# A change to a kernel

A Trainium2 kernel in Tile for eight cores. Each change is traced through the code before it is run; then its result is given, and at the end why.

## The inputs

From the reference program:

~~~python
D_MODEL = 1024
BATCH = 1
SEQ = 512
DEPTH = 1
D_MIX = D_MODEL
D_A = D_MIX // 2
A_GROUPS = 4
A_DH = D_A // A_GROUPS
A_CHUNK = 128
D_B = D_MIX - D_A
B_HEADS = 8
B_DH = D_B // B_HEADS
B_BLOCK = 256
B_TOPK = 3
B_QCHUNK = 64
D_IN_PROJ = 2 * D_A + 3 * D_B
D_PLE = 256
N_GROUPS = 4
EXP_PER_GROUP = 8
N_EXPERTS = N_GROUPS * EXP_PER_GROUP
D_FF_EXP = 256
TOP_K_EXP = 2
MOE_TCHUNK = 2048
EPS = 1e-6
NEG = -1e30
kernel_name = "hymba_gmlp_moba_hiermoe_block"
_drawn_inputs = setup_float32
def setup_float32(seed: int = 0) -> dict:
    key = jax.random.key(0)
    ks = jax.random.split(key, 24)
    f = jnp.float32
    nrm = lambda k, shape, s: jax.random.normal(k, shape, f) * s
    gain = lambda k, shape: 1.0 + 0.05 * jax.random.normal(k, shape, f)
    L = DEPTH
    return {
        "x": jax.random.normal(ks[0], (BATCH, SEQ, D_MODEL), f),
        "p": jax.random.normal(ks[1], (DEPTH, BATCH, SEQ, D_PLE), f),
        "g_mix": gain(ks[2], (L, D_MODEL)),
        "w_in": nrm(ks[3], (L, D_MODEL, D_IN_PROJ), D_MODEL ** -0.5),
        "g_v_a": gain(ks[4], (L, D_A)),
        "w_s": nrm(ks[5], (L, A_GROUPS, A_CHUNK, A_CHUNK), A_CHUNK ** -0.5),
        "b_s": 1.0 + 0.1 * jax.random.normal(ks[6], (L, A_GROUPS, A_CHUNK), f),
        "g_q": gain(ks[7], (L, B_DH)),
        "g_k": gain(ks[8], (L, B_DH)),
        "g_out_a": gain(ks[9], (L, D_A)),
        "g_out_b": gain(ks[10], (L, D_B)),
        "w_out": nrm(ks[11], (L, D_MIX, D_MODEL), D_MIX ** -0.5),
        "g_ffn": gain(ks[12], (L, D_MODEL)),
        "w_group": nrm(ks[13], (L, D_MODEL, N_GROUPS), D_MODEL ** -0.5),
        "w_expert": nrm(ks[14], (L, D_MODEL, N_EXPERTS), D_MODEL ** -0.5),
        "w_gate_e": nrm(ks[15], (L, N_EXPERTS, D_MODEL, D_FF_EXP), D_MODEL ** -0.5),
        "w_up_e": nrm(ks[16], (L, N_EXPERTS, D_MODEL, D_FF_EXP), D_MODEL ** -0.5),
        "w_down_e": nrm(ks[17], (L, N_EXPERTS, D_FF_EXP, D_MODEL), D_FF_EXP ** -0.5),
        "g_ple": gain(ks[18], (L, D_MODEL)),
        "w_ple": nrm(ks[19], (L, D_PLE, D_MODEL), D_PLE ** -0.5),
        "w_ple_gate": nrm(ks[20], (L, D_MODEL, D_MODEL), D_MODEL ** -0.5),
    }
def setup_float32(seed=0):
    import zlib
    import numpy as np
    out = dict(_drawn_inputs(seed))
    spreads = {}
    factors = {'g_ple': 8.0}
    for name, (base, spread) in spreads.items():
        noise = np.random.default_rng([zlib.crc32(name.encode()), seed]).standard_normal(out[name].shape)
        drawn = base * np.exp(spread * noise) if base else spread * noise
        out[name] = __import__('jax').numpy.asarray(drawn.astype(out[name].dtype))
    for name, factor in factors.items():
        out[name] = (out[name] * factor).astype(out[name].dtype)
    return out
def setup_inputs():
    return {k: jnp.asarray(v).astype(jnp.bfloat16) for k, v in setup_float32(0).items()}
~~~

## The kernel

This version passes the check below.

~~~python
import concourse.bass as bass
from concourse import mybir
from concourse.masks import make_identity
BF = mybir.dt.bfloat16
F32 = mybir.dt.float32
U32 = mybir.dt.uint32
I32 = mybir.dt.int32
AF = mybir.ActivationFunctionType
ALU = mybir.AluOpType
AX = mybir.AxisListType.X
ALL = ("core_a", "core_b", "hbm")
GRP = ("core_a", "core_b")
RG = [list(range(8))]
EPS = 1e-6
NEG = -1e30
def input_shard_spec():
    return {
        "p": (None, None, ALL, None),
        "g_v_a": (None, ALL),
        "w_s": (None, GRP, None, None),
        "b_s": (None, GRP, None),
    }
def kernel(tc, ins, outs):
    nc = tc.nc
    V, A, G, T, S = nc.vector, nc.scalar, nc.gpsimd, nc.tensor, nc.sync
    pid = S.partition_id()
    pidv = V.partition_id()
    order = tc.manual_schedule(engines={mybir.EngineType.PE, mybir.EngineType.Activation, mybir.EngineType.DVE})
    with tc.sbuf_pool(name="sb", bufs=1) as sb, tc.psum_pool(name="ps", bufs=1) as ps, order:
        def st(shape, dt, name, tag=None, bufs=1):
            if tag is None:
                return sb.tile(shape, dt, name=name)
            return sb.tile(shape, dt, name=name, tag=tag, bufs=bufs)
        def pt(name):
            return ps.tile([128, 1024], BF, name=name, tag="t", bufs=2)
        def pm(name):
            bank[0] = (bank[0] + 1) % 5
            return ps.tile([128, 512], F32, name=name, tag="m%d" % bank[0], bufs=1)
        def ptf(name):
            return ps.tile([128, 512], F32, name=name, tag="t", bufs=2)
        bank = [0]
        wmb = ps.tile([128, 512], F32, name="wmb", tag="wm", bufs=1)
        def warm(n):
            for _ in range(n):
                T.matmul(wmb[:], lhsT=ones[:], rhs=ones[:].unsqueeze(1).to_broadcast([128, 4, 128]), start=True, stop=True)
        ones = st([128, 128], BF, "ones")
        V.memset(ones[:], 1.0)
        g_raw = st([8, 128], BF, "g_raw")
        A.dma_start(out=g_raw[:], in_=ins["g_mix"][0].rearrange("(k p) -> k p", p=128))
        x_sb = st([128, 4, 1024], BF, "x_sb", "x8")
        xv = ins["x"][0].rearrange("(n p) d -> p n d", p=128)
        for j in range(4):
            S.dma_start(out=x_sb[:, j], in_=xv[:, j])
        w = st([128, 8, 384], BF, "w")
        W = ins["w_in"][0].rearrange("(k p) c -> p k c", p=128)
        own = pid * 64
        S.dma_start(out=w[:, :, 0:64], in_=W[:, :, bass.ds(own, 64)])
        S.dma_start(out=w[:, :, 64:128], in_=W[:, :, bass.ds(512 + own, 64)])
        S.dma_start(out=w[:, :, 128:192], in_=W[:, :, bass.ds(512 + (pid + 1 - 2 * (pid % 2)) * 64, 64)])
        for i in range(3):
            S.dma_start(out=w[:, :, 192 + i * 64:256 + i * 64], in_=W[:, :, bass.ds(1024 + 512 * i + own, 64)])
        idn = st([128, 128], BF, "idn")
        make_identity(nc, idn[:])
        r_raw = st([32, 128], BF, "r_raw")
        V.memset(r_raw[:], 0.0)
        ws_raw = st([128, 128], BF, "ws_raw")
        gv_b = st([128, 64], BF, "gv_b")
        G.dma_start(out=r_raw[24:25, 0:64], in_=ins["g_q"][0:1])
        G.dma_start(out=r_raw[25:26, 0:64], in_=ins["g_k"][0:1])
        G.dma_start(out=r_raw[26:27], in_=ins["b_s"][0])
        G.dma_start(out=ws_raw[:], in_=ins["w_s"][0, 0])
        G.dma_start(out=gv_b[:], in_=ins["g_v_a"][0:1].to_broadcast([128, 64]))
        cmask = st([128, 128], BF, "cmask")
        V.memset(cmask[:], 0.0)
        G.affine_select(out=cmask[:], in_=cmask[:], compare_op=ALU.is_ge, fill=NEG, base=0,
                        pattern=[[-1, 128]], channel_multiplier=1)
        G.dma_start(out=r_raw[0:8], in_=ins["g_ffn"][0].rearrange("(k p) -> k p", p=128))
        G.dma_start(out=r_raw[8:16], in_=ins["g_ple"][0].rearrange("(k p) -> k p", p=128))
        G.dma_start(out=r_raw[16:24, 0:64], in_=ins["g_out_a"][0].rearrange("(k p) -> k p", p=64))
        G.dma_start(out=r_raw[16:24, 64:128], in_=ins["g_out_b"][0].rearrange("(k p) -> k p", p=64))
        epst = st([128, 1], F32, "epst")
        V.memset(epst[:], EPS)
        hones = st([128, 128], BF, "hones")
        V.memset(hones[:], 0.0)
        V.memset(hones[0:64, 0:64], 1.0)
        V.memset(hones[64:128, 64:128], 1.0)
        ltri = st([128, 128], BF, "ltri")
        G.affine_select(out=ltri[:], in_=ones[:], compare_op=ALU.is_gt, fill=0.0, base=0,
                        pattern=[[1, 128]], channel_multiplier=-1)
        zer = st([128, 128], BF, "zer")
        G.memset(zer[:], 0.0)
        yTp = st([128, 8, 384], BF, "yTp")
        G.memset(yTp[:], 0.0)
        iota1 = st([128, 256], BF, "iota1")
        G.iota(iota1[:], pattern=[[1, 256]], base=1, channel_multiplier=0, allow_small_or_imprecise_dtypes=True)
        iota32 = st([64, 32], F32, "iota32")
        G.iota(iota32[:], pattern=[[1, 32]], base=0, channel_multiplier=0, allow_small_or_imprecise_dtypes=True)
        cst = st([1, 8], BF, "cst")
        G.memset(cst[:], 0.0)
        G.memset(cst[:, 4:5], -128.0)
        ni = st([1, 12], I32, "ni")
        G.memset(ni[:], 1)
        off = st([128, 4], F32, "off")
        G.memset(off[:, 0:1], 0.0)
        xe = st([128, 8, 384], BF, "xe")
        G.memset(xe[:, :, 256:384], 0.0)
        xo_raw = st([64, 1024], BF, "xo_raw")
        S.dma_start(out=xo_raw[:], in_=ins["x"][0, bass.ds(own, 64)])
        wo = st([128, 8, 1024], BF, "wo")
        S.dma_start(out=wo[0:64], in_=ins["w_out"][0, 0:512].rearrange("(r p) d -> p r d", p=64))
        S.dma_start(out=wo[64:128], in_=ins["w_out"][0, 512:1024].rearrange("(r p) d -> p r d", p=64))
        wr = st([128, 8, 40], BF, "wr")
        S.dma_start(out=wr[:, :, 0:32], in_=ins["w_expert"][0].rearrange("(k p) e -> p k e", p=128))
        for i in range(2):
            S.dma_start(out=wr[:, :, 32 + 4 * i:36 + 4 * i], in_=ins["w_group"][0].rearrange("(k p) e -> p k e", p=128))
        p_sb = st([64, 256], BF, "p_sb")
        S.dma_start(out=p_sb[:], in_=ins["p"][0, 0])
        wp = st([128, 2, 1024], BF, "wp")
        S.dma_start(out=wp[:], in_=ins["w_ple"][0].rearrange("(k p) d -> p k d", p=128))
        wg = st([128, 4, 8, 256], BF, "wg")
        wu = st([128, 4, 8, 256], BF, "wu")
        wd = st([128, 4, 2, 1024], BF, "wd")
        wpg = st([128, 8, 1024], BF, "wpg")
        slots = {"g": (wg, "w_gate_e"), "u": (wu, "w_up_e"), "d": (wd, "w_down_e")}
        def load_w(names, gate=None, gp=0):
            for nm in names.split():
                if nm[0] == "p":
                    h = int(nm[1])
                    dst = wpg[:, 4 * h:4 * h + 4]
                    src = ins["w_ple_gate"][0, 512 * h:512 * h + 512].rearrange("(k p) d -> p k d", p=128)
                else:
                    t, key = slots[nm[0]]
                    dst = t[:, int(nm[1])]
                    src = ins[key][0, bass.ds(pid + 8 * int(nm[1]), 1)].rearrange("o (k p) f -> p (o k) f", p=128)
                if gate is not None:
                    G.tensor_copy(dst[gp:gp + 1, 0, 0:1], gate)
                S.dma_start(out=dst, in_=src)
        load_w("g0 u0 d0")
        A.preload_act_table_set("natural_log_exp_and_others")
        warm(5)
        t = pt("gt")
        T.transpose(t[:, 0:8], g_raw[:], idn[0:8, 0:8])
        gmx = st([128, 8], F32, "gmx")
        V.tensor_copy(gmx[:], t[:, 0:8])
        xT = st([128, 8, 512], BF, "xT", "xT8")
        junk = st([128, 1024], BF, "junk", "junk")
        ssx = st([128, 4], F32, "ssx")
        for j in range(4):
            t = pt("xt")
            for k in range(8):
                T.transpose(t[:, k * 128:(k + 1) * 128], x_sb[:, j, k * 128:(k + 1) * 128], idn[:])
            V.tensor_tensor(xT[:, :, j * 128:(j + 1) * 128], t[:].rearrange("p (k q) -> p k q", k=8),
                            gmx[:].unsqueeze(2).to_broadcast([128, 8, 128]), op=ALU.mult)
            A.activation(junk[:], x_sb[:, j], AF.Square, accum_out=ssx[:, j:j + 1])
            warm(1)
        rsx = st([128, 4], F32, "rsx")
        lnx = st([128, 4], F32, "lnx")
        A.activation(lnx[:], ssx[:], AF.Ln, bias=epst[:, 0:1], scale=1.0 / 1024)
        A.activation(rsx[:], lnx[:], AF.Exp, scale=-0.5)
        A.preload_act_table(AF.Gelu_apprx_tanh)
        ga = st([128, 4, 192], BF, "ga")
        qkv = st([128, 4, 3, 64], BF, "qkv")
        for i in range(4):
            a = pm("pa")
            for k in range(8):
                T.matmul(a[:, 0:192], lhsT=xT[:, k, i * 128:(i + 1) * 128], rhs=w[:, k, 0:192], start=k == 0, stop=k == 7)
            A.activation(ga[:, i], a[:, 0:192], AF.Gelu_apprx_tanh, scale=rsx[:, i:i + 1])
        gav = ga[:, :, 64:192]
        sqv = st([128, 4, 128], BF, "sqv")
        V.tensor_tensor(sqv[:], gav, gav, op=ALU.mult)
        ssv = st([128, 4], F32, "ssv")
        V.reduce_sum(ssv[:], sqv[:], axis=AX)
        A.preload_act_table_set("natural_log_exp_and_others")
        ssqk = st([128, 4, 2], F32, "ssqk")
        sqk = st([128, 4, 128], BF, "sqk")
        for i in range(4):
            a = pm("pb")
            for k in range(8):
                T.matmul(a[:, 0:192], lhsT=xT[:, k, i * 128:(i + 1) * 128], rhs=w[:, k, 192:384], start=k == 0, stop=k == 7)
            A.activation(sqk[:, i], a[:, 0:128], AF.Square, scale=rsx[:, i:i + 1])
            V.reduce_sum(ssqk[:, i], sqk[:, i].rearrange("p (a b) -> p a b", a=2), axis=AX)
            V.tensor_scalar(qkv[:, i].rearrange("p a b -> p (a b)"), a[:, 0:192], rsx[:, i:i + 1], None, op0=ALU.mult)
        lnq = st([128, 8], F32, "lnq")
        rsqk = st([128, 4, 2], F32, "rsqk")
        A.activation(lnq[:], ssqk[:].rearrange("p i a -> p (i a)"), AF.Ln, bias=epst[:, 0:1], scale=1.0 / 64)
        A.activation(rsqk[:].rearrange("p i a -> p (i a)"), lnq[:], AF.Exp, scale=-0.5)
        t = pt("gt2")
        T.transpose(t[:, 0:32], r_raw[:], idn[0:32, 0:32])
        gT = st([128, 32], F32, "gT")
        V.tensor_copy(gT[:], t[:, 0:32])
        gqk = st([64, 1], F32, "gqk")
        V.scalar_tensor_tensor(out=gqk[:], in0=gT[0:64, 24:25], scalar=0.125, in1=gT[0:64, 25:26], op0=ALU.mult, op1=ALU.mult)
        wst = st([128, 128], BF, "wst")
        G.affine_select(out=ws_raw[:], in_=ws_raw[:], compare_op=ALU.is_ge, fill=0.0, base=0,
                        pattern=[[-1, 128]], channel_multiplier=1)
        t = pt("wt")
        T.transpose(t[:, 0:128], ws_raw[:], idn[:])
        V.tensor_copy(wst[:], t[:, 0:128])
        qn = st([128, 4, 2, 64], BF, "qn")
        V.tensor_tensor(qn[:], qkv[:, :, 0:2], rsqk[:].unsqueeze(3).to_broadcast([128, 4, 2, 64]), op=ALU.mult)
        rsv = st([128, 4], F32, "rsv")
        lnv = st([128, 4], F32, "lnv")
        A.activation(lnv[:], ssv[:], AF.Ln, bias=epst[:, 0:1], scale=1.0 / 128)
        A.activation(rsv[:], lnv[:], AF.Exp, scale=-0.5)
        vn = st([128, 4, 64], BF, "vn")
        for i in range(4):
            V.scalar_tensor_tensor(out=vn[:, i], in0=ga[:, i, 64:128], scalar=rsv[:, i:i + 1], in1=gv_b[:], op0=ALU.mult, op1=ALU.mult)
        warm(7)
        tk = pt("tk")
        tq = pt("tq")
        for a, tt in ((1, tk), (0, tq)):
            for i in range(4):
                T.transpose(tt[0:64, i * 128:(i + 1) * 128], qn[:, i, a], idn[:])
        mx = pm("mx")
        T.matmul(mx[:, 0:256], lhsT=wst[:], rhs=vn[:].rearrange("p i b -> p (i b)"), start=True, stop=True)
        qT = st([64, 512], BF, "qT")
        kT = st([64, 512], BF, "kT")
        A.activation(kT[:], tk[0:64, 0:512], AF.Copy)
        V.tensor_scalar(qT[:], tq[0:64, 0:512], gqk[:, 0:1], None, op0=ALU.mult)
        ya = st([128, 4, 64], BF, "ya")
        V.scalar_tensor_tensor(out=ya[:], in0=mx[:, 0:256].rearrange("p (i b) -> p i b", i=4), scalar=gT[:, 26:27], in1=ga[:, :, 0:64], op0=ALU.add, op1=ALU.mult)
        warm(1)
        nmx = st([128, 4], F32, "nmx")
        rsum = st([128, 4], F32, "rsum")
        rinv = st([128, 4], F32, "rinv")
        pr = {}
        for i in (3, 2, 1, 0):
            n = (i + 1) * 128
            s = pm("sc")
            T.matmul(s[:, 0:n], lhsT=qT[:, i * 128:n], rhs=kT[:, 0:n], start=True, stop=False)
            T.matmul(s[:, i * 128:n], lhsT=idn[:], rhs=cmask[:], start=False, stop=True)
            V.tensor_reduce(nmx[:, i:i + 1], s[:, 0:n], axis=AX, op=ALU.max, negate=True)
            pr[i] = st([128, n], BF, "pr%d" % i)
            A.activation(pr[i][:], s[:, 0:n], AF.Exp, bias=nmx[:, i:i + 1], accum_out=rsum[:, i:i + 1])
        tA = pt("tA")
        tB = pt("tB")
        for i in range(4):
            T.transpose(tB[0:64, 512 + i * 128:512 + (i + 1) * 128], ya[:, i], idn[:])
        warm(3)
        yT = st([128, 512], BF, "yT", "yT")
        o = pm("o")
        prT3 = st([128, 512], BF, "prT3")
        prT2 = st([128, 384], BF, "prT2")
        prT10 = st([128, 384], BF, "prT10")
        prT = [prT10[:, 256:384], prT10[:, 0:256], prT2[:], prT3[:]]
        tpos = [tA[:, 768:896], tA[:, 512:768], tB[:, 0:384], tA[:, 0:512]]
        def norm(i):
            V.reciprocal(rinv[:, i:i + 1], rsum[:, i:i + 1])
            V.tensor_scalar(pr[i][:], pr[i][:], rinv[:, i:i + 1], None, op0=ALU.mult)
        def flip(i):
            for b in range(i + 1):
                T.transpose(tpos[i][:, b * 128:(b + 1) * 128], pr[i][:, b * 128:(b + 1) * 128], idn[:])
        def pv(i):
            for b in range(i + 1):
                T.matmul(o[64:128, i * 128:(i + 1) * 128], lhsT=qkv[:, b, 2], rhs=prT[i][:, b * 128:(b + 1) * 128], start=b == 0, stop=b == i)
        norm(3)
        flip(3)
        norm(2)
        flip(2)
        A.activation(prT2[:], tpos[2], AF.Copy)
        V.tensor_copy(prT3[:], tpos[3])
        norm(1)
        norm(0)
        flip(1)
        flip(0)
        pv(3)
        A.activation(yT[0:64], tB[0:64, 512:1024], AF.Copy)
        V.tensor_copy(prT10[:], tA[:, 512:896])
        pv(2)
        pv(1)
        pv(0)
        A.activation(yT[64:128, 256:512], o[64:128, 256:512], AF.Copy)
        V.tensor_copy(yT[64:128, 0:256], o[64:128, 0:256])
        yr = st([128, 8, 64], BF, "yr")
        with tc.collective(replica_groups=RG, shared_outs=[yr[:]], sems=1) as cc:
            (rv,) = cc.sems
            inc = cc.remote_dma_broadcast_einops(yr[:], yT[:], remote_sem=rv, rearrange="R p (S t) -> S p R t")
            cc.wait_inc(rv, inc, acquire=[yr[:]])
        def bk(g):
            return g.unsqueeze(2).to_broadcast([128, 8, 64])
        def bt(r):
            return r.unsqueeze(1).to_broadcast([128, 8, 64])
        def colsum_rsqrt(s, n, name):
            ln = st([128, 64], F32, name + "l")
            rs = st([128, 64], F32, name + "r")
            A.activation(ln[:], s[:, 0:64], AF.Ln, bias=epst[:, 0:1], scale=1.0 / n)
            A.activation(rs[:], ln[:], AF.Exp, scale=-0.5)
            return rs
        t = pt("xot")
        for k in range(8):
            T.transpose(t[:, k * 64:(k + 1) * 64], xo_raw[:, k * 128:(k + 1) * 128], idn[0:64, 0:64])
        xo = st([128, 8, 64], BF, "xo")
        V.tensor_copy(xo[:].rearrange("p k t -> p (k t)"), t[:, 0:512])
        tpp = pt("tpp")
        for k in range(2):
            T.transpose(tpp[:, k * 64:(k + 1) * 64], p_sb[:, k * 128:(k + 1) * 128], idn[0:64, 0:64])
        pTs = st([128, 2, 64], BF, "pTs")
        V.tensor_copy(pTs[:].rearrange("p k t -> p (k t)"), tpp[:, 0:128])
        warm(1)
        pp = pm("pp")
        for m in range(8):
            for k in range(2):
                T.matmul(pp[:, m * 64:(m + 1) * 64], lhsT=wp[:, k, m * 128:(m + 1) * 128], rhs=pTs[:, k], start=k == 0, stop=k == 1)
        ple = st([128, 8, 64], BF, "ple")
        A.activation(ple[:].rearrange("p m t -> p (m t)"), pp[:], AF.Copy)
        warm(4)
        wrf = st([128, 8, 40], F32, "wrf")
        V.tensor_tensor(wrf[:], wr[:], gT[:, 0:8].unsqueeze(2).to_broadcast([128, 8, 40]), op=ALU.mult)
        ysq = st([128, 8, 64], BF, "ysq", "sq")
        V.tensor_tensor(ysq[:], yr[:], yr[:], op=ALU.mult)
        s = pm("cs")
        for k in range(8):
            T.matmul(s[:, 0:64], lhsT=hones[:], rhs=ysq[:, k], start=k == 0, stop=k == 7)
        rsy = colsum_rsqrt(s, 512, "rsy")
        yg = st([128, 8, 64], F32, "yg")
        V.tensor_tensor(yg[:], yr[:], bk(gT[:, 16:24]), op=ALU.mult)
        yn = st([128, 8, 64], BF, "yn")
        V.tensor_tensor(yn[:], yg[:], bt(rsy[:]), op=ALU.mult)
        load_w("g1 u1 d1", yT[64:65, 0:1], 64)
        warm(5)
        bank[0] = 4
        h = st([128, 8, 64], F32, "h")
        hg = st([128, 8, 64], BF, "hg")
        hsq = st([128, 8, 64], BF, "hsq", "sq")
        ph = [pm("pha"), pm("phb")]
        for hh in range(2):
            m4 = slice(4 * hh, 4 * hh + 4)
            for m in range(4):
                for r in range(8):
                    T.matmul(ph[hh][:, m * 64:(m + 1) * 64], lhsT=wo[:, r, (4 * hh + m) * 128:(4 * hh + m + 1) * 128], rhs=yn[:, r], start=r == 0, stop=r == 7)
            V.tensor_tensor(h[:, m4], ph[hh][:, 0:256].rearrange("p (m t) -> p m t", m=4), xo[:, m4], op=ALU.add)
            V.tensor_tensor(hg[:, m4], h[:, m4], gT[:, 4 * hh:4 * hh + 4].unsqueeze(2).to_broadcast([128, 4, 64]), op=ALU.mult)
            A.activation(hsq[:, m4], h[:, m4], AF.Square)
        snd = st([64, 2, 512], BF, "snd")
        ths = [pt("th0"), pt("th1")]
        ph2 = pm("hs")
        pl = pm("pl")
        lnh = st([64, 1], F32, "lnh")
        rsh = st([64, 1], F32, "rsh")
        cmb = st([64, 33], BF, "cmb")
        hxt = st([128, 2, 4, 512], BF, "hxt", "x8")
        cx = st([128, 4, 33], BF, "cx")
        with tc.collective(replica_groups=RG, shared_outs=[hxt[:, 0], hxt[:, 1], cx[:]], sems=3) as cc:
            incs = []
            for hh in range(2):
                ks = range(4 * hh, 4 * hh + 4)
                for k in ks:
                    T.transpose(ths[hh][0:64, (k % 4) * 128:(k % 4 + 1) * 128], hg[:, k], idn[:])
                for k in ks:
                    T.matmul(pl[0:64, 0:40], lhsT=h[:, k], rhs=wrf[:, k], start=k == 0, stop=k == 7)
                for k in ks:
                    T.matmul(ph2[0:64, 0:1], lhsT=hsq[:, k], rhs=ones[:, 0:1], start=k == 0, stop=k == 7)
                A.activation(snd[:, hh], ths[hh][0:64, 0:512], AF.Copy)
                incs.append(cc.remote_dma_broadcast_einops(hxt[:, hh], snd[:, hh], remote_sem=cc.sems[hh], repeat="R (j p) f -> S (R p) j f", sizes={"j": 4}))
            A.activation(lnh[:], ph2[0:64, 0:1], AF.Ln, bias=epst[0:64, 0:1], scale=1.0 / 1024)
            A.activation(rsh[:], lnh[:], AF.Exp, scale=-0.5)
            A.activation(cmb[:, 32:33], rsh[:], AF.Copy)
            bank[0] = 4
            G0, G1, GU, Y0, Y1 = (pm(n) for n in ("G0", "G1", "GU", "Y0", "Y1"))
            for bk_ in (G0, G1, Y1, GU, Y0):
                T.matmul(bk_[:], lhsT=zer[:], rhs=ones[:].unsqueeze(1).to_broadcast([128, 4, 128]), start=True, stop=True)
            warm(7)
            gm = st([64, 8], F32, "gm")
            gi = st([64, 8], U32, "gi")
            V.max(gm[:], pl[0:64, 32:40])
            V.max_index(gi[:], gm[:], pl[0:64, 32:40])
            pen = st([64, 4], F32, "pen")
            V.tensor_tensor(pen[:], iota32[:, 0:4], gi[:, 0:1].to_broadcast([64, 4]), op=ALU.not_equal)
            em = st([64, 4, 8], F32, "em")
            V.scalar_tensor_tensor(out=em[:], in0=pen[:].unsqueeze(2).to_broadcast([64, 4, 8]), scalar=NEG, in1=pl[0:64, 0:32].rearrange("p (g e) -> p g e", g=4), op0=ALU.mult, op1=ALU.add)
            ngm = st([64, 1], F32, "ngm")
            V.tensor_scalar(ngm[:], gm[:, 0:1], rsh[:, 0:1], -1.0, op0=ALU.mult, op1=ALU.mult)
            e8 = st([64, 8], F32, "e8")
            ei = st([64, 8], U32, "ei")
            emf = em[:].rearrange("p g e -> p (g e)")
            V.max(e8[:], emf)
            dl = st([64, 1], F32, "dl")
            V.tensor_tensor(dl[:], e8[:, 1:2], e8[:, 0:1], op=ALU.subtract)
            gex = st([64, 4], F32, "gex")
            gsum = st([64, 1], F32, "gsum")
            A.activation(gex[:], pl[0:64, 32:36], AF.Exp, bias=ngm[:, 0:1], scale=rsh[:, 0:1], accum_out=gsum[:])
            ex = st([64, 1], F32, "ex")
            A.activation(ex[:], dl[:], AF.Exp, scale=rsh[:, 0:1])
            A.preload_act_table(AF.Silu)
            V.max_index(ei[:], e8[:], emf)
            oh = st([64, 2, 32], F32, "oh")
            V.tensor_tensor(oh[:], iota32[:].unsqueeze(1).to_broadcast([64, 2, 32]), ei[:, 0:2].unsqueeze(2).to_broadcast([64, 2, 32]), op=ALU.is_equal)
            den = st([64, 1], F32, "den")
            V.scalar_tensor_tensor(out=den[:], in0=ex[:], scalar=1.0, in1=gsum[:], op0=ALU.add, op1=ALU.mult)
            c1 = st([64, 32], F32, "c1")
            V.scalar_tensor_tensor(out=c1[:], in0=oh[:, 1], scalar=ex[:, 0:1], in1=oh[:, 0], op0=ALU.mult, op1=ALU.add)
            V.reciprocal(den[:], den[:])
            V.tensor_scalar(cmb[:, 0:32], c1[:], den[:, 0:1], None, op0=ALU.mult)
            incs.append(cc.remote_dma_broadcast_einops(cx[:], cmb[:], remote_sem=cc.sems[2], repeat="R (j p) f -> S (R p) j f", sizes={"j": 4}))
            for hh in range(2):
                cc.wait_inc(cc.sems[hh], incs[hh], acquire=[hxt[:, hh]])
            cc.wait_inc(cc.sems[2], incs[2], acquire=[cx[:]])
        load_w("g2 u2 d2 g3 u3 d3 p0", cmb[0:1, 0:1])
        macc = st([128, 4144], BF, "macc", "xT8")
        pieces = ((0, 4), (4, 2), (6, 2))
        pads = ((0, 16), (2064, 16), (3104, 16))
        for a, n in pads:
            G.memset(macc[:, a:a + n], 0.0)
        def cut(t_, i, pad):
            a_, n_ = pieces[i]
            b_ = 512 * a_ + 16 * i
            return t_[:, b_ + (0 if pad else 16):b_ + 16 + 512 * n_]
        maccs = [cut(macc, i, False).rearrange("p (S m t) -> p S m t", S=8, m=n) for i, (a, n) in enumerate(pieces)]
        cxe = cx[:, :, 0:32].rearrange("p j (g e) -> p j g e", e=8)[:, :, :, bass.ds(pidv, 1)]
        mk = st([128, 4, 4], BF, "mk")
        V.tensor_scalar(mk[:].unsqueeze(3), cxe, 0.0, None, op0=ALU.is_gt)
        mks = st([128, 4], BF, "mks")
        with nc.allow_low_precision("counts up to four"):
            V.reduce_sum(mks[:], mk[:].rearrange("p j e -> p e j"), axis=AX)
        pk = ptf("pk")
        pkv = pk[:, 0:16].rearrange("p (j e) -> p j e", j=4)
        T.matmul(pk[:, 0:16], lhsT=ones[0:1], rhs=ones[0:1, 0:16], start=True, stop=False)
        T.matmul(pk[:, 0:16], lhsT=ltri[:], rhs=mk[:].rearrange("p j e -> p (j e)"), start=False, stop=False)
        for j in range(3):
            T.matmul(pkv[:, j + 1:4], lhsT=ones[:], rhs=mk[:, j:j + 1].to_broadcast([128, 3 - j, 4]), start=False, stop=False)
        for e in range(3):
            T.matmul(pkv[:, :, e + 1:4], lhsT=ones[:], rhs=mks[:, e:e + 1].unsqueeze(1).to_broadcast([128, 4, 3 - e]), start=False, stop=e == 2)
        pn = ptf("pn")
        T.matmul(pn[:, 0:8], lhsT=ones[0:1], rhs=cst[:], start=True, stop=False)
        T.matmul(pn[:, 0:4], lhsT=ones[:], rhs=mks[:], start=False, stop=False)
        for e in range(3):
            T.matmul(pn[:, 4:8 - e], lhsT=ones[:], rhs=mks[:, e:e + 1].to_broadcast([128, 4 - e]), start=False, stop=False)
        T.matmul(pn[:, 4:5], lhsT=ones[:], rhs=mks[:, 3:4], start=False, stop=True)
        rsq = st([128, 4], F32, "rsq")
        V.tensor_copy(rsq[:].unsqueeze(2), cx[:, :, 32:33])
        warm(3)
        rk = st([128, 4, 4], F32, "rk")
        V.tensor_tensor(rk[:], pkv, mk[:], op=ALU.mult)
        prk = st([128, 4], F32, "prk")
        V.reduce_sum(prk[:], rk[:], axis=AX)
        P = st([128, 4, 256], BF, "P")
        for j in range(4):
            V.tensor_scalar(P[:, j, 0:128], iota1[:, 0:128], prk[:, j:j + 1], rsq[:, j:j + 1], op0=ALU.is_equal, op1=ALU.mult)
        V.tensor_scalar(ni[:, 0:5], pn[0:1, 0:5], 64.0, 128.0, op0=ALU.max, op1=ALU.min)
        V.tensor_scalar(ni[:, 5:8], pn[0:1, 5:8], 256.0, None, op0=ALU.min)
        for j in range(4):
            V.tensor_scalar(P[:, j, 128:256], iota1[:, 128:256], prk[:, j:j + 1], rsq[:, j:j + 1], op0=ALU.is_equal, op1=ALU.mult)
        cts = st([1, 8], F32, "cts")
        A.activation(cts[:], pn[0:1, 0:8], AF.Copy)
        for e in range(1, 4):
            A.activation(off[:, e:e + 1], pn[:, 8 - e:9 - e], AF.Copy)
        co = st([128, 4, 4], F32, "co")
        V.tensor_copy(co[:].unsqueeze(3), cxe)
        cw1 = st([128, 4], F32, "cw1")
        V.reduce_sum(cw1[:], co[:], axis=AX)
        tot = st([1, 8], F32, "tot")
        V.tensor_reduce(tot[:, 0:1], cts[:, 0:5], axis=AX, op=ALU.max)
        G.tensor_scalar(tot[:, 2:3], tot[:, 0:1], 128.0, None, op0=ALU.is_gt)
        for i in range(1, 4):
            G.tensor_scalar(tot[:, 3 + i:4 + i], tot[:, 0:1], 128.0 * i, None, op0=ALU.is_gt)
        G.tensor_tensor(tot[:, 4:5], tot[:, 4:5], tot[:, 5:6], op=ALU.add)
        G.tensor_tensor(tot[:, 4:5], tot[:, 4:5], tot[:, 6:7], op=ALU.add)
        G.tensor_scalar(tot[:, 4:5], tot[:, 4:5], 1.0, None, op0=ALU.add)
        G.tensor_scalar(ni[:, 10:11], tot[:, 2:3], 2048.0, 16.0, op0=ALU.mult, op1=ALU.add)
        G.tensor_scalar(ni[:, 11:12], tot[:, 2:3], 1024.0, 16.0, op0=ALU.mult, op1=ALU.add)
        G.tensor_scalar(ni[:, 9:10], tot[:, 2:3], tot[:, 4:5], None, op0=ALU.mult)
        ET = mybir.EngineType
        Q = st([128, 4, 256], BF, "Q")
        for j in range(4):
            V.tensor_scalar(Q[:, j], iota1[:], prk[:, j:j + 1], cw1[:, j:j + 1], op0=ALU.is_equal, op1=ALU.mult)
        def load_regs(eng, et, n, shapes):
            _, v = nc.values_load_multi_w_load_instructions(ni[0:1, 0:n], engines=[et], min_val=0, max_val=256, skip_runtime_bounds_check_because="clamped where they are written")
            r = [eng.shape_register(i) for i in range(len(shapes))]
            for a in range(0, len(r), 4):
                eng.move_shape(r[a:a + 4], [f(v) for f in shapes[a:a + 4]])
            return r, v
        def sh(ap, e):
            return ap.shape_from_register(regs[e])
        def gather(half):
            c0 = half * 128
            for hh, g in enumerate((Y0, Y1) if half else (G0, G1)):
                for j in range(4):
                    for m in range(4):
                        o_, r_ = g[:, m * 128:(m + 1) * 128], P[:, j, c0:c0 + 128]
                        if half:
                            o_, r_ = sh(o_, 4), sh(r_, 4)
                        T.matmul(o_, lhsT=hxt[:, hh, j, m * 128:(m + 1) * 128], rhs=r_, start=j + m == 0, stop=j == 3, skip_group_check=True)
                x_, g_ = xe[:, 4 * hh:4 * hh + 4, c0:c0 + 128], g[:].rearrange("p (m s) -> p m s", m=4)
                if hh:
                    A.activation(x_, g_, AF.Copy)
                else:
                    V.tensor_copy(x_, g_)
        def gate_up(e):
            gu = wmb if e % 2 else GU
            for m, wt in enumerate((wg, wg, wu, wu)):
                f = (m % 2) * 128
                for k in range(8):
                    T.matmul(sh(gu[:, m * 128:(m + 1) * 128], e), lhsT=wt[:, e, k, f:f + 128], rhs=sh(xs[e][:, k, 0:128], e), start=k == 0, stop=k == 7)
            sl = st([128, 256], BF, "sl", "sl", 2)
            A.activation(sl[:], gu[:, 0:256], AF.Silu)
            aT = st([128, 2, 128], BF, "aT", "aT", 2)
            V.tensor_tensor(aT[:].rearrange("p f s -> p (f s)"), gu[:, 256:512], sl[:], op=ALU.mult)
            return aT
        def down(e, aT):
            o_ = start[e - 1] if e else 0
            for hh, y in enumerate((Y0, Y1)):
                for m in range(4):
                    for f in range(2):
                        mm = hh * 4 + m
                        T.matmul(y[:, m * 128:(m + 1) * 128].shape_from_register(regs[e]), lhsT=wd[:, e, f, mm * 128:(mm + 1) * 128], rhs=aT[:, f].shape_from_register(regs[e]), start=f == 0, stop=f == 1)
                yv = y[:].rearrange("p (m s) -> p m s", m=4)
                if hh:
                    A.activation(yTp[:, 4:8, bass.ds(o_, 128)], yv, AF.Copy)
                else:
                    V.tensor_copy(yTp[:, 0:4, bass.ds(o_, 128)], yv)
        Sc = st([128, 2, 512], BF, "Sc")
        ye = st([128, 2, 1024], BF, "ye")
        aT = {}
        gather(0)
        regs, pv_ = load_regs(T, ET.PE, 9, [lambda v, e=e: [(v[8], v[e])] for e in range(5)])
        gather(1)
        _, start = nc.values_load_multi_w_load_instructions(ni[0:1, 5:8], engines=[ET.DVE, ET.Activation], min_val=0, max_val=256, skip_runtime_bounds_check_because="clamped where they are written")
        start = start[::-1]
        xs = {0: xe}
        for e in range(1, 4):
            xs[e] = st([128, 8, 128], BF, "xs%d" % e)
            V.tensor_copy(xs[e][:], xe[:, :, bass.ds(start[e - 1], 128)])
        aT[0] = gate_up(0)
        aT[1] = gate_up(1)
        down(0, aT[0])
        aT[2] = gate_up(2)
        down(1, aT[1])
        tsc = pt("tsc")
        for b in range(2):
            for j in range(4):
                T.transpose(tsc[:, b * 512 + j * 128:b * 512 + (j + 1) * 128], Q[:, j, b * 128:(b + 1) * 128], idn[:])
        for b in range(2):
            V.tensor_copy(Sc[:, b].rearrange("p (R j q) -> p j R q", R=8, j=4), tsc[:, b * 512:b * 512 + 512].rearrange("p (j R q) -> p j R q", j=4, R=8))
        aT[3] = gate_up(3)
        down(2, aT[2])
        _, wmo = nc.values_load_multi_w_load_instructions(ni[0:1, 10:12], engines=[ET.DVE], min_val=16, max_val=2064, skip_runtime_bounds_check_because="one of two constants")
        rmo = [V.shape_register(i) for i in (0, 1, 1)]
        for i in range(2):
            V.move_shape([rmo[i]], [[(1, wmo[i])]])
        npass = nc.values_load(ni[0:1, 9:10], min_val=0, max_val=4, skip_runtime_bounds_check_because="at most four passes")
        down(3, aT[3])
        with tc.If(npass > 0):
            V.memset(macc[:], 0.0)
            rk1 = st([128, 4, 4], F32, "rk1")
            V.tensor_tensor(rk1[:], mk[:], off[:].unsqueeze(1).to_broadcast([128, 4, 4]), op=ALU.mult)
            V.tensor_tensor(rk1[:], rk[:], rk1[:], op=ALU.subtract)
            with tc.For_i(0, 4, 1) as e:
                rke = st([128, 4], F32, "rke")
                V.tensor_copy(rke[:].unsqueeze(2), rk1[:, :, bass.ds(e, 1)])
                coe = st([128, 4], F32, "coe")
                V.tensor_copy(coe[:].unsqueeze(2), co[:, :, bass.ds(e, 1)])
                with tc.For_i(0, npass, 1):
                    Px = P[:, :, 0:128]
                    Qx = P[:, :, 128:256]
                    for j in range(4):
                        V.tensor_scalar(Px[:, j], iota1[:, 0:128], rke[:, j:j + 1], rsq[:, j:j + 1], op0=ALU.is_equal, op1=ALU.mult)
                        V.tensor_scalar(Qx[:, j], iota1[:, 0:128], rke[:, j:j + 1], coe[:, j:j + 1], op0=ALU.is_equal, op1=ALU.mult)
                    V.tensor_scalar(rke[:], rke[:], -128.0, None, op0=ALU.add)
                    xx = xe[:, :, 0:128]
                    for hh in range(2):
                        for j in range(4):
                            T.matmul(G0[:], lhsT=Px[:, j], rhs=hxt[:, hh, j], start=j == 0, stop=j == 3)
                        xr = st([128, 512], BF, "xr", "sq")
                        V.tensor_copy(xr[:], G0[:])
                        tx = pt("tx")
                        for m in range(4):
                            T.transpose(tx[:, m * 128:(m + 1) * 128], xr[:, m * 128:(m + 1) * 128], idn[:])
                        V.tensor_copy(xx[:, 4 * hh:4 * hh + 4], tx[:, 0:512].rearrange("p (m s) -> p m s", m=4))
                    T.matmul(GU[:], lhsT=zer[:], rhs=hxt[:, 0, 0], start=True, stop=False, skip_group_check=True)
                    with tc.For_i(0, 8, 1) as k:
                        for m, wt in enumerate((wg, wu)):
                            T.matmul(GU[:, m * 256:(m + 1) * 256], lhsT=xe[:, bass.ds(k, 1), 0:128], rhs=wt[:, bass.ds(e, 1), bass.ds(k, 1), :], start=False, stop=False, skip_group_check=True)
                    sx = st([128, 256], BF, "sx", "sl", 2)
                    A.activation(sx[:], GU[:, 0:256], AF.Silu)
                    ax = st([128, 256], BF, "ax", "aT", 2)
                    V.tensor_tensor(ax[:], GU[:, 256:512], sx[:], op=ALU.mult)
                    tx = pt("tx")
                    for f in range(2):
                        T.transpose(tx[:, 512 + f * 128:640 + f * 128], ax[:, f * 128:(f + 1) * 128], idn[:])
                    for j in range(4):
                        T.transpose(tx[:, j * 128:(j + 1) * 128], Qx[:, j], idn[:])
                    axT = st([128, 256], BF, "axT", "aT", 2)
                    V.tensor_copy(axT[:], tx[:, 512:768])
                    Sx = st([128, 512], BF, "Sx", "yT")
                    V.tensor_copy(Sx[:].rearrange("p (R j q) -> p j R q", R=8, j=4), tx[:, 0:512].rearrange("p (j R q) -> p j R q", j=4, R=8))
                    yx = st([128, 1024], BF, "yx", "junk")
                    for hh, y in enumerate((Y0, Y1)):
                        for f in range(2):
                            T.matmul(y[:], lhsT=axT[:, f * 128:(f + 1) * 128], rhs=wd[:, bass.ds(e, 1), f, hh * 512:(hh + 1) * 512], start=f == 0, stop=f == 1)
                        V.tensor_copy(yx[:, hh * 512:(hh + 1) * 512], y[:])
                    for m in range(8):
                        g = (G0, G1)[m % 2]
                        T.matmul(g[:], lhsT=yx[:, m * 128:(m + 1) * 128], rhs=Sx[:], start=True, stop=True)
                        mv = maccs[0 if m < 4 else m // 2 - 1]
                        mi = mv[:, :, m if m < 4 else m % 2]
                        V.tensor_tensor(mi, g[:].rearrange("p (S t) -> p S t", S=8), mi, op=ALU.add)
        tyes = [pt("tye0"), pt("tye1")]
        for hh in range(2):
            for b in range(2):
                for m in range(4 * hh, 4 * hh + 4):
                    T.transpose(tyes[b][:, m * 128:(m + 1) * 128], yTp[:, m, b * 128:(b + 1) * 128], idn[:])
                hs_ = slice(512 * hh, 512 * hh + 512)
                if b:
                    A.activation(ye[:, b, hs_], tyes[b][:, hs_], AF.Copy)
                else:
                    V.tensor_copy(ye[:, b, hs_], tyes[b][:, hs_])
        load_w("p1", ye[0:1, 1, 512:513])
        rec = st([128, 8, 8, 64], BF, "rec")
        recs = [rec[:, a:a + n].rearrange("p m t2 t -> p (m t2 t)").rearrange("p (R f) -> p R f", R=8) for a, n in pieces]
        mo = st([128, 4144], BF, "mo", "mo", 1)
        for i in range(3):
            G.memset(cut(mo, i, True)[:, 0:16], 0.0)
        mos = [cut(mo, i, False).rearrange("p (S m t) -> p S m t", S=8, m=n) for i, (a, n) in enumerate(pieces)]
        with tc.collective(replica_groups=RG, shared_outs=[r for r in recs], sems=3) as cc:
            incs = []
            for i, (a, n) in enumerate(pieces):
                for m in range(n):
                    q = pm("q")
                    for b in range(2):
                        T.matmul(q[:], lhsT=ye[:, b, (a + m) * 128:(a + m + 1) * 128], rhs=Sc[:, b], start=b == 0, stop=b == 1)
                    qv = q[:].rearrange("p (S t) -> p S t", S=8)
                    if m % 2:
                        A.activation(mos[i][:, :, m], qv, AF.Copy)
                    else:
                        V.tensor_copy(mos[i][:, :, m], qv)
                V.tensor_copy(cut(mo, i, True).shape_from_register(rmo[i]), cut(macc, i, True).shape_from_register(rmo[i]))
                incs.append(cc.remote_dma_broadcast_einops(recs[i], mos[i].rearrange("p S m t -> p S (m t)"), remote_sem=cc.sems[i], rearrange="R p S f -> S p R f"))
            for i in range(3):
                cc.wait_inc(cc.sems[i], incs[i], acquire=[recs[i]])
        A.preload_act_table_set("natural_log_exp_and_others")
        h2 = st([128, 8, 64], F32, "h2")
        qsq = st([128, 8, 64], BF, "qsq", "sq")
        hp = st([128, 8, 64], BF, "hp")
        s = ptf("cs")
        warm(13)
        for i, (a, n) in enumerate(pieces):
            mm = slice(a, a + n)
            bank[0] = i - 1 if i else 4
            pr2 = pm("pr2")
            for r in range(8):
                T.matmul(pr2[:, 0:n * 64], lhsT=idn[:], rhs=recs[i][:, r], start=r == 0, stop=r == 7)
            V.tensor_tensor(h2[:, mm], pr2[:, 0:n * 64].rearrange("p (m t) -> p m t", m=n), h[:, mm], op=ALU.add)
            V.tensor_tensor(hp[:, mm], h2[:, mm], gT[:, 8 + a:8 + a + n].unsqueeze(2).to_broadcast([128, n, 64]), op=ALU.mult)
            A.activation(qsq[:, mm], h2[:, mm], AF.Square)
        bank[0] = 3
        pg = pm("pg")
        for i, (k0, k1) in enumerate(((0, 4), (4, 8))):
            if i:
                for k in range(8):
                    T.matmul(s[:, 0:64], lhsT=ones[:], rhs=qsq[:, k], start=k == 0, stop=k == 7)
            for m in range(8):
                for k in range(k0, k1):
                    T.matmul(pg[:, m * 64:(m + 1) * 64], lhsT=wpg[:, k, m * 128:(m + 1) * 128], rhs=hp[:, k], start=m + k == 0, stop=m + k == 14, skip_group_check=True)
        rsp = colsum_rsqrt(s, 1024, "rsp")
        A.preload_act_table(AF.Sigmoid)
        z = st([128, 8, 64], F32, "z")
        sg = st([128, 8, 64], BF, "sg")
        oT = st([128, 8, 64], BF, "oT")
        fin = [st([64, 512], BF, "fin%d" % i) for i in range(2)]
        fxt = st([128, 2, 4, 512], BF, "fxt", "x8")
        fx = [fxt[:, 0], fxt[:, 1]]
        ov = outs[0][0].rearrange("(P j) d -> P j d", j=4)
        with tc.collective(replica_groups=RG, shared_outs=fx, sems=2) as cc:
            incs = []
            rb = rsp[:].unsqueeze(1).to_broadcast([128, 4, 64])
            halves = (slice(0, 4), slice(4, 8))
            tos = [pt("to0"), pt("to1")]
            for hh, m4 in enumerate(halves):
                V.tensor_tensor(z[:, m4], pg[:, 256 * hh:256 * hh + 256].rearrange("p (m t) -> p m t", m=4), rb, op=ALU.mult)
                A.activation(sg[:, m4], z[:, m4], AF.Sigmoid)
            for hh, m4 in enumerate(halves):
                V.tensor_tensor(sg[:, m4], sg[:, m4], ple[:, m4], op=ALU.mult)
                V.tensor_tensor(oT[:, m4].rearrange("p m (j q) -> p m q j", j=4), sg[:, m4].rearrange("p m (q j) -> p m q j", j=4), h2[:, m4].rearrange("p m (q j) -> p m q j", j=4), op=ALU.add)
                for m in range(4):
                    T.transpose(tos[hh][0:64, m * 128:(m + 1) * 128], oT[:, 4 * hh + m], idn[:])
            A.activation(fin[0][:], tos[0][0:64, 0:512], AF.Copy)
            V.tensor_copy(fin[1][:], tos[1][0:64, 0:512])
            for hh in range(2):
                incs.append(cc.remote_dma_broadcast_einops(fx[hh], fin[hh][:], remote_sem=cc.sems[hh], repeat="R (j p) f -> S (R p) j f", sizes={"j": 4}))
            for hh in range(2):
                cc.wait_inc(cc.sems[hh], incs[hh], acquire=[fx[hh]])
        for hh in range(2):
            (S if hh else A).dma_start(out=ov[:, :, 512 * hh:512 * hh + 512], in_=fx[hh])
~~~

## The check

Each version is built for the chip and then run in the instruction-level simulator with its race detector on. The run must end, and the outputs must be finite and agree with the reference within bounds. A version can fail by a data race, a semaphore race, a deadlock, NaN or inf, wrong values, a read of memory that it has not written, or a refusal by the build. The simulator fills memory that was never written with NaN and refuses most reads of bytes that still belong to an earlier tile. Tile gives a tile its slot at its first write; tiles of one tag take their slots in the order in which the code first writes them, while other ready work may be reordered; a deadlock over slots is found when the kernel is built.

## Change 1, to the kernel above

~~~diff
--- before.py
+++ after.py
@@ -1,5 +1,6 @@
 import concourse.bass as bass
 from concourse import mybir
+from concourse.libnrt import PhysicalAddress, get_dma_mask_from_physical, logical_to_physical_core_id
 from concourse.masks import make_identity
 BF = mybir.dt.bfloat16
 F32 = mybir.dt.float32
@@ -659,7 +660,7 @@
         fin = [st([64, 512], BF, "fin%d" % i) for i in range(2)]
         fxt = st([128, 2, 4, 512], BF, "fxt", "x8")
         fx = [fxt[:, 0], fxt[:, 1]]
-        ov = outs[0][0].rearrange("(P j) d -> P j d", j=4)
+        ov = outs[0][0].rearrange("(j P) d -> P j d", j=4)
         with tc.collective(replica_groups=RG, shared_outs=fx, sems=2) as cc:
             incs = []
             rb = rsp[:].unsqueeze(1).to_broadcast([128, 4, 64])
@@ -670,14 +671,23 @@
                 A.activation(sg[:, m4], z[:, m4], AF.Sigmoid)
             for hh, m4 in enumerate(halves):
                 V.tensor_tensor(sg[:, m4], sg[:, m4], ple[:, m4], op=ALU.mult)
-                V.tensor_tensor(oT[:, m4].rearrange("p m (j q) -> p m q j", j=4), sg[:, m4].rearrange("p m (q j) -> p m q j", j=4), h2[:, m4].rearrange("p m (q j) -> p m q j", j=4), op=ALU.add)
+                V.tensor_tensor(oT[:, m4], sg[:, m4], h2[:, m4], op=ALU.add)
                 for m in range(4):
                     T.transpose(tos[hh][0:64, m * 128:(m + 1) * 128], oT[:, 4 * hh + m], idn[:])
             A.activation(fin[0][:], tos[0][0:64, 0:512], AF.Copy)
             V.tensor_copy(fin[1][:], tos[1][0:64, 0:512])
-            for hh in range(2):
-                incs.append(cc.remote_dma_broadcast_einops(fx[hh], fin[hh][:], remote_sem=cc.sems[hh], repeat="R (j p) f -> S (R p) j f", sizes={"j": 4}))
-            for hh in range(2):
-                cc.wait_inc(cc.sems[hh], incs[hh], acquire=[fx[hh]])
+            for arm in tc.SwitchCoreId([mybir.EngineType.Pool], n=128):
+                rank = arm.logical % 8
+                root = logical_to_physical_core_id(arm.logical - rank, arm.node_id_4)
+                to = PhysicalAddress.from_phys(root, node_id=arm.node_id_4)
+                ranks = [logical_to_physical_core_id(arm.logical - rank + r, arm.node_id_4) for r in range(8)]
+                total = sum(get_dma_mask_from_physical(r, root).bit_count() for r in ranks)
+                half = (rank % 2) * 64
+                for hh in range(2):
+                    cc.remote_dma(fx[hh][half:half + 64, rank // 2], fin[hh][:], remote_sem=cc.sems[hh], pid=to.pnc, routing_id=to.rid,
+                                  dma_engine_mask=get_dma_mask_from_physical(arm.pa.phys, root))
+                if rank == 0:
+                    for hh in range(2):
+                        cc.wait_inc(cc.sems[hh], total, acquire=[fx[hh]])
         for hh in range(2):
             (S if hh else A).dma_start(out=ov[:, :, 512 * hh:512 * hh + 512], in_=fx[hh])
~~~

### Trace

1. Hunks in order.
   - Import hunk: adds `PhysicalAddress`, `get_dma_mask_from_physical` and `logical_to_physical_core_id`, names used only in the last hunk.
   - `ov` hunk: the DRAM view goes from `"(P j) d -> P j d"` to `"(j P) d -> P j d"`, still [128, 4, 1024].
   - `oT` hunk: the add loses its token permutation. It touches `oT`, `sg` and `h2`.
   - Send hunk: two broadcasts of `fin[hh]` become two `cc.remote_dma` calls per core, to one root. Destination is `fx[hh][half:half + 64, rank // 2]`, semaphores are `cc.sems[0]` and `cc.sems[1]`, inside a `SwitchCoreId` on Pool.
   - Wait hunk: two `cc.wait_inc` on every core become two waits under `if rank == 0`.
   - The closing `dma_start` lines are unchanged and read `fx[hh]` on every core.

2. Import names. `arm.logical`, `arm.node_id_4` and `arm.pa.phys` feed host-side arithmetic, so `rank`, `half`, `total` and the masks are Python numbers in each arm. The library bodies are not printed, so whether each call accepts these arguments stays open. Nothing in the printed lines contradicts them.

3. Token order before the change. `oT` was written as `"p m (j q) -> p m q j"` on both sides, each view splitting 64 tokens as token = 16j+q with j outer. Input and output carry the same rearrangement, so the element mapping is the identity: `oT[p, m, t] = sg[p, m, t] + h2[p, m, t]` for either form. Is that consistent with the old `ov`? The old broadcast used `repeat="R (j p) f -> S (R p) j f"`: source row 16j+p of rank R goes to partition 16R+p, slot j. The old `ov` placed partition P, slot j at row 4P+j, so rank R covers rows 64R+4p+j. That needs source row 16j+p to hold token 4p+j, so the old output view must have been permuted.

4. Correction to step 3. The old operands are `oT[...].rearrange("p m (j q) -> p m q j")` for the output and `"p m (q j) -> p m q j"` for the two inputs. The groups differ. Output position 16j+q receives input token 4q+j, which is exactly the permutation needed. The new plain add leaves token t at column t. After the transpose, row t of `fin[hh]` holds token t of the core.

5. New placement. Rank 0: `half` = 0, slot 0, so tokens 0..63 go to partitions 0..63. Rank 3: `half` = 64, slot 1, so tokens 192..255 go to partitions 64..127, and `ov` reads partition 64, slot 1 as row 128+64 = 192. Rank 7: `half` = 64, slot 3, partition 64 is row 384+64 = 448 = 7·64. The token map is right for the root. Columns `512*hh` pair with `fx[hh]`, whose last dimension is 512. This closes for rank 0.

6. Operand shapes. `fx[hh]` is `fxt[:, hh]`, [128, 4, 512]. The slice [64 partitions, 512] matches `fin[hh]` [64, 512] in BF. Partitions come from dim 0 on both sides and each row is 1024 contiguous bytes. Nothing leaves the tile: the largest slot is 3 and the largest partition is 127. The eight ranks write disjoint (half, slot) pairs, so no two remote writes meet.

7. The new operands' bytes. `fin[0]` is written by `A.activation(fin[0][:], ...)` and `fin[1]` by `V.tensor_copy(fin[1][:], ...)`, both before the Pool arms in code order. Tile records these as dependencies of the sends. The new add's inputs `sg` and `h2` are fully written for `m4` by the multiply above and by the earlier `pr2` loop.

8. Semaphore count on the root. Each rank sends one DMA per `hh` with `dma_engine_mask=get_dma_mask_from_physical(arm.pa.phys, root)`. `total` sums the bit counts of the same function over all eight physical ids. If each masked engine adds one, `cc.sems[hh]` reaches `total` exactly when all eight have landed. The Trainium skill's DMA page says each participating engine's last descriptor is a strongly ordered +1 after its data, which fits this count. How `remote_dma` posts increments under a mask is not printed. The two halves have separate semaphores, so one half cannot fill the other's wait. Rank 0 includes itself among the eight senders. The race suspicion closes on the printed arithmetic.

9. Can the root's slot be overwritten early? `fxt` shares tag "x8" with `x_sb` and `hxt`. The last readers of `hxt` are the gathers and the overflow `If`, all before `load_w("p1", ...)` and the third collective. The collective lists `shared_outs=fx`, as the earlier collectives list theirs; the handshake itself is not printed. A possible race there is unsupported by any visible line.

10. Which cores write `fx`? On every arm `to` is built from `root = logical_to_physical_core_id(arm.logical - rank, ...)`. For logical 3, `arm.logical - rank` = 0; for logical 7 it is 0; for logical 11 it is 8. Every send therefore targets the rank 0 core of its group. On rank 0, `fx` gets 8 × 64 rows per half, complete. On ranks 1..7 no instruction, local or remote, writes a byte of `fx`.

11. Which cores read `fx`? The final loop `(S if hh else A).dma_start(out=ov[:, :, 512 * hh:512 * hh + 512], in_=fx[hh])` stands outside the arms and outside any rank condition, so it runs on all eight cores. On rank 3 the source is all 128 partitions and four slots of `fxt`, 8192 bytes per partition. The "x8" slot last held `hxt`, [128, 2, 4, 512] BF, also 8192 bytes, received in the second collective. `fxt` has had no write on that core.

12. Could the read be skipped or excused on ranks 1..7? The removed waits carried `acquire=[fx[hh]]` on every core; the new ones sit under `if rank == 0`, so those ranks neither wait for nor acquire the buffer. Being named in `shared_outs` declares a remote writer to the builder, but puts no bytes there. The stated check refuses most reads of bytes that still belong to an earlier tile. Here those bytes are `hxt`'s, and the first output DMA on a non-root core reads them. Even if that refusal did not happen, the output of ranks 1..7 would hold old `hxt` data rather than the result. Whether only the root's output is compared is not printed; the read itself still happens on each core.

13. Ordering of the DMA on the root. The output DMAs depend on the Pool waits' acquire of `fx[hh]`, and rank 0 executes them. No hang is visible: ranks 1..7 wait for nothing there, and rank 0 waits for eight sends that every arm issues.

14. Ranking. The token map, shapes and counts hold for rank 0. The certain fault is the unconditional read of `fx` on seven cores that nothing has written, met at the first closing `dma_start` on whichever of them gets there first. Wrong values would follow only if the stale read were permitted. A pass would need those seven cores' reads and outputs to be ignored. The forecast is a refused read of an earlier tile's bytes.

Verdict before the run: it reads memory that it has not written, or goes out of bounds (chance of passing: 23 in 100).

### Result

The version read memory that it had not written, or went out of bounds.

~~~text
concourse.bass_interp.WorkerFailure: Worker process crashed during simulation: 4 (exit code 1), 6 (exit code 1)
Worker 4 raised RuntimeError: Attempt to read data for sbuf tensor fxt_1494 (id: 150) accessed memory that's potentially conflicting with
- hxt_642 (line 34, id: 87)
(The other workers' errors are in this exception's `raised`, and on stderr.)
~~~

## Trying a fix

Step 11 already found this: worker 4's read of `fxt_1494` is the closing `dma_start` on a non-root core, where the "x8" bytes still belong to `hxt_642`. A repair can confine both output reads to the core that receives `fx`, the arm with `rank == 0`.

~~~diff
--- before.py
+++ after.py
@@ -690,4 +690,4 @@
                     for hh in range(2):
                         cc.wait_inc(cc.sems[hh], total, acquire=[fx[hh]])
-        for hh in range(2):
-            (S if hh else A).dma_start(out=ov[:, :, 512 * hh:512 * hh + 512], in_=fx[hh])
+                    for hh in range(2):
+                        G.dma_start(out=ov[:, :, 512 * hh:512 * hh + 512], in_=fx[hh])
~~~

Only the root now reads `fx`, and inside an arm that read waits for the arm's own count, after all eight senders have filled both halves. The Pool queue fits the Pool switch. Ranks 1 to 7 write no output, so the try fails if the check compares theirs. The count `total` under a DMA mask is also unproved, because the first fault could have hidden a mismatch. A pass is somewhat more likely than a failure. Chance of passing: 64 in 100.

The patched version passed the check.

The run confirms that reads of `fx` confined to the root pass, and with them the API calls, the count `total` and the handshake, in the simulator only; the patched version was not run on a chip. The patch cures the fault. It gives up the two issuing queues, since `G` now issues both reads. The pass does not show whether the other ranks' outputs are ignored or shared with the root's.

## Why change 1 failed

The rule is the check's own: it refuses most reads of bytes that still belong to an earlier tile, a `dma_start`'s source among them. In the passing kernel `repeat="R (j p) f -> S (R p) j f"` filled `fx` on every core, so an output read on every core was sound.

A chip would copy stale `hxt` bytes to the output of seven cores. Whether that output is separate, ignored or shared with the root's is not printed, so the harm is unclear; not run.

The trace in hindsight. The forecast was right, by the right cause; steps 10 and 11 decided it: one destination, eight readers.

Step 3, "the element mapping is the identity", is false: output position 16j+q takes token 4q+j; step 4 corrects it. Step 12, "neither wait for nor acquire", and step 13, "ranks 1..7 wait for nothing there", are false: a dependent after the join waits for the largest count over the arms, and the join pads the other arms to it. Step 13, "the Pool waits' acquire", is false: `cc.wait_inc` by default executes nothing and holds no engine.

Steps 2, 8 and 9 rested on unprinted library code; the patched version's pass settles the API calls, the mask count and the handshake in the simulator only. The message settles step 12's refusal.

To carry over. When a broadcast to every core becomes a send to one root, check that each later read of the destination runs only on cores where its bytes have been written; a wait under a rank condition does not restrict reads placed after the arms.
